# A change to a kernel

A Trainium2 kernel in raw Bass. Each change is traced through the code before it is run; then its result is given, and at the end why.

## The inputs

From the reference program:

~~~python
D_MODEL = 1024
BATCH = 1
SEQ = 1024
DEPTH = 2
CTX_LEN = 256
GRID_W = 64
NORM_EPS = 1e-6
MLSTM_WIDTH = 512
MLSTM_HEADS = 4
MLSTM_HEAD_DIM = MLSTM_WIDTH // MLSTM_HEADS
MLSTM_CHUNK = 64
RWKV_WIDTH = 512
RWKV_HEAD_DIM = 64
RWKV_HEADS = RWKV_WIDTH // RWKV_HEAD_DIM
RWKV_DECAY_LORA = 64
RWKV_ICLR_LORA = 64
RWKV_LN_EPS = 64e-5
HGRN_WIDTH = 512
HGRN_HEADS = 4
HGRN_CHUNK = 32
HYENA_WIDTH = 512
HYENA_BANDS = 16
HYENA_POS_DIM = 1 + 2 * HYENA_BANDS
HYENA_FILTER_HIDDEN = 64
HYENA_SIN_FREQ = 1.0
HYENA_FAST_DECAY = 0.3
HYENA_SLOW_DECAY = 1.5
HYENA_TARGET = 1e-2
HYENA_MOD_SHIFT = 0.05
EVEN_SPLITS = (MLSTM_WIDTH,) * 5 + (4 * MLSTM_HEADS,) + (RWKV_WIDTH,) * 4 + (2 * RWKV_DECAY_LORA, 2 * RWKV_ICLR_LORA)
EVEN_IN = sum(EVEN_SPLITS)
ODD_SPLITS = (HGRN_WIDTH,) * 5 + (HYENA_WIDTH,) * 4
ODD_IN = sum(ODD_SPLITS)
MIX_WIDTH_EVEN = MLSTM_WIDTH + RWKV_WIDTH
MIX_WIDTH_ODD = HGRN_WIDTH + HYENA_WIDTH
kernel_name = 'hybrid_mlstm_rwkv7_hgrn2_hyena_dit'
~~~

The reference program's inputs, by name, type and shape:

~~~text
x: float32 [1, 1024, 1024]
c: float32 [1, 1024]
ctx: float32 [1, 256, 1024]
c_ctx: float32 [1024]
l0_norm_g: float32 [1024]
l0_mod_w: float32 [1024, 3072]
l0_mod_b: float32 [3072]
l0_w_in: float32 [1024, 4880]
l0_w_out: float32 [1024, 1024]
l0_mlstm_conv_w: float32 [3, 1024]
l0_mlstm_gate_b: float32 [16]
l0_mlstm_norm_g: float32 [512]
l0_rwkv_mu: float32 [3, 512]
l0_rwkv_w0: float32 [2, 512]
l0_rwkv_w_up: float32 [2, 64, 512]
l0_rwkv_a0: float32 [2, 512]
l0_rwkv_a_up: float32 [2, 64, 512]
l0_rwkv_k_k: float32 [512]
l0_rwkv_k_a: float32 [512]
l0_rwkv_r_k: float32 [8, 64]
l0_rwkv_ln_w: float32 [512]
l0_rwkv_ln_b: float32 [512]
hgrn_lower_bounds: float32 [2, 512]
l1_norm_g: float32 [1024]
l1_mod_w: float32 [1024, 3072]
l1_mod_b: float32 [3072]
l1_w_in: float32 [1024, 4608]
l1_w_out: float32 [1024, 1024]
l1_hgrn_norm_g: float32 [512]
l1_hyena_short_w: float32 [3, 1536]
l1_hyena_short_b: float32 [1536]
l1_hyena_w1: float32 [33, 64]
l1_hyena_b1: float32 [64]
l1_hyena_w2: float32 [64, 64]
l1_hyena_b2: float32 [64]
l1_hyena_w3: float32 [64, 1024]
l1_hyena_bias: float32 [512]
final_norm_g: float32 [1024]
~~~

## The kernel

This version passes the check below. Parts that the changes do not touch are left out, as marked.

~~~python
from contextlib import ExitStack
import numpy as np
import concourse.bass as bass
from concourse import mybir
F32 = mybir.dt.float32
U32 = mybir.dt.uint32
ALU = mybir.AluOpType
ACT = mybir.ActivationFunctionType
AX = mybir.AxisListType
P = 128
D = 1024
KT = D // P
CTX, LAT = 256, 1024
TOK = CTX + LAT
TILES = TOK // P
CTX_TILES = CTX // P
W = 512
# ... lines 18 to 24 left out
R_HEADS, R_DIM, R_CHUNK = 8, 64, 64
# ... lines 26 to 38 left out
CONSTS, N_CONSTS = columns([("ident", 128), ("ones", 128), ("head_ones", 128), ("row2", 256)])
# ... lines 40 to 59 left out
class Program:
# ... lines 61 to 72 left out
        self.psum = ctx.enter_context(nc.psum_tensor("psum", [P, 8, BANK], F32))
# ... lines 74 to 91 left out
    def const(self, name, rows=P):
        at, width = CONSTS[name]
        return self.consts[0:rows, at:at + width]
# ... lines 95 to 106 left out
def stage_modulated_norm(p, x, hT, ahead):
    nc = p.nc
    SLOTS, GROUPS_OF_ROWS, LATE_TILES = 4, 4, 3
    MOD, TURNED = 0, 6
# ... lines 111 to 135 left out
    with ExitStack() as local:
# ... lines 137 to 144 left out
        with nc.Block() as block:
# ... lines 146 to 168 left out
            def _(pe):
# ... lines 170 to 175 left out
                def turn(i):
# ... lines 177 to 179 left out
                    for k in range(KT):
                        last = nc.tensor.transpose(p.psum[:, TURNED + k // 4, (k % 4) * P:(k % 4 + 1) * P],
                                                   xt[:, i % SLOTS, k * P:(k + 1) * P], p.const("ident"))
# ... lines 183 to 190 left out
                for c in range(WT):
                    last = nc.tensor.transpose(p.psum[:, MOD + 1, c * P:(c + 1) * P], rows[:, c * P:(c + 1) * P], p.const("ident"))
# ... lines 193 to 214 left out
            def _(dve):
# ... lines 216 to 224 left out
                def copy(i):
                    dve.wait_ge(turned, i + 1)
                    for half in range(2):
                        src = p.psum[:, TURNED + half, :].rearrange("p (k t) -> p k t", k=4)
                        k4 = slice(4 * half, 4 * half + 4)
                        last = nc.vector.tensor_copy(hT[:, k4, i * P:(i + 1) * P], src)
                    last.then_inc(copied, 1)
# ... lines 232 to 237 left out
                for i in range(early_tiles):
                    norm(i + 1)
                    copy(i)
# ... lines 241 to 247 left out
                copy(early_tiles)
# ... lines 249 to 261 left out
                for i in range(early_tiles + 1, TILES):
                    if i + 1 < TILES:
                        norm(i + 1)
                    copy(i)
# ... lines 266 to 269 left out
def stage_project(p, name, hT, w_dram, jobs, finish={}, silu={}, store={}, loads=(), save=None, lower={}, ahead=None, gate=None):
    nc = p.nc
    SLOTS = 2
    BANKS = 7 if gate else 8
# ... lines 274 to 432 left out
    before, here, after = taps
# ... lines 434 to 445 left out
def turned_tile(p, y, t, bank):
    for h in range(WT):
        last = p.nc.tensor.transpose(p.psum[:, bank, h * P:(h + 1) * P], y[:, t, h * P:(h + 1) * P], p.const("ident"))
    return last
def turned_chunks(p, y, t, bank):
    part = lambda q: slice(R_DIM * q, R_DIM * q + R_DIM)
    for c in range(2):
        for j in range(WT):
            to = slice(j * P + c * R_CHUNK, j * P + (c + 1) * R_CHUNK)
            for q in range(2):
                last = p.nc.tensor.matmul(p.psum[part(q), bank, to], y[part(1 - q), 2 * t + c, j, :],
                                          p.const("ident")[part(1 - q), part(1 - q)], start=True, stop=True)
# ... lines 458 to 503 left out
def const_rwkv():
    C = R_CHUNK
# ... lines 506 to 508 left out
        before = (s < t) if d == 0 else (s > t)
# ... lines 510 to 540 left out
def stage_mlstm(p, hT, w_in, qT, kT, v_aug, work, query_log, masks, cols, carry_wide, y, sums, taps, down, spill):
    nc = p.nc
    H, C, R = M_HEADS, M_CHUNK, GATE_ROWS
    BANKS, PIECES, GATE_BEATS, STEP_BEATS = 2, 4, 14, 6
# ... lines 545 to 556 left out
    N = len(steps)
# ... lines 558 to 560 left out
    LOGS, SCORES, INSIDE, SHARED, FILL = 0, 1, (2, 4), (4, 6), 6
# ... lines 562 to 570 left out
    BEATS = GATE_BEATS + STEP_BEATS * N
    due = [4 * (m + 1) if m < GATE_BEATS else
           4 * GATE_BEATS + (ends[-1] - 4 * GATE_BEATS) * (m + 1 - GATE_BEATS) // (STEP_BEATS * N) for m in range(BEATS)]
    ends_in = [min(m for m in range(BEATS) if due[m] >= end) for end in ends]
    with ExitStack() as local:
# ... lines 576 to 593 left out
        capped, weights, keys = (part_of_work(2, H, C) for _ in range(3))
        den = part_of_work(2, 3, H)
        chunked = lambda a: a.rearrange("r (c t) -> r c t", t=M_CHUNK)
        with nc.Block() as block:
# ... lines 598 to 605 left out
            def _(pe):
# ... lines 607 to 626 left out
                def turn_gates():
                    pe.wait_ge(sig["exps_ready"], 4)
                    for n, row in enumerate((key_log, query_scale, peak, key_scale)):
                        for c in range(TILES):
                            last = nc.tensor.transpose(p.psum[:, n, c * R:(c + 1) * R], row[:, c * P:(c + 1) * P],
                                                       p.const("ident")[0:R, 0:R])
# ... lines 633 to 648 left out
                def turn_keys(i):
# ... lines 650 to 652 left out
                    for h in range(H):
                        last = nc.tensor.transpose(turned_bank[:, h * P:(h + 1) * P], kT[:, h, c * C:(c + 1) * C], p.const("ident"))
# ... lines 655 to 680 left out
                def update(i):
                    d, c = steps[i]
                    pe.wait_ge(sig["scaled"], i + 1)
                    for h in range(H):
                        last = nc.tensor.matmul(head_of(SHARED, h), keys[:, i % 2, h, :], v_aug[:, c, h, :], start=True, stop=True)
# ... lines 686 to 693 left out
                for i in range(N):
# ... lines 695 to 698 left out
                    if i + 1 < N:
# ... lines 700 to 709 left out
            def _(act):
# ... lines 711 to 735 left out
                def scale_keys(i):
# ... lines 737 to 740 left out
                    for h in range(H):
                        nc.scalar.activation(keys[:, i % 2, h, :], turned_bank[:, h * P:(h + 1) * P], ACT.Copy,
# ... lines 743 to 774 left out
                for i in range(N):
# ... lines 776 to 781 left out
                    if i + 1 < N:
# ... lines 783 to 789 left out
                square(N - 1)
# ... lines 791 to 803 left out
            def _(dve):
# ... lines 805 to 918 left out
                for i in range(N):
# ... lines 920 to 923 left out
                    if i + 1 < N:
# ... lines 925 to 927 left out
                update_state(N - 1)
# ... lines 929 to 959 left out
def stage_gate_and_prepare(p, hT, free, w_in, y, sums, mix, spill, bonus_dram, operands, down, up, mix_k, chunk_decay):
# ... lines 961 to 964 left out
    PROJECT, TURN, RING, SMALL = 0, 2, 3, 7
# ... lines 966 to 997 left out
    with ExitStack() as local:
# ... lines 999 to 1004 left out
        queries, keys = (free[:, 2 * n * TOK:2 * (n + 1) * TOK].rearrange("p (c k t) -> p c k t", k=2, t=R_CHUNK) for n in (2, 3))
# ... lines 1006 to 1011 left out
        with nc.Block() as block:
# ... lines 1013 to 1035 left out
            def _(pe):
# ... lines 1037 to 1067 left out
                def sum_squares(j):
                    pe.wait_ge(sig["squares_ready"], j + 1)
                    for t in range(TILES):
                        last = nc.tensor.matmul(p.psum[:, SMALL, 2 * t:2 * t + 2], squares[:, t * P:(t + 1) * P],
                                                p.const("head_ones")[:, 0:P:R_DIM], start=True, stop=True)
                    last.then_inc(sig["norms_ready"], 1)
                def turn_inverse(j):
                    pe.wait_ge(sig["inverse_ready"], j + 1)
                    nc.tensor.transpose(p.psum[0:2 * TILES, SMALL, 0:P], norms[:, 2, :], p.const("ident")).then_inc(sig["inverse_turned"], 1)
                def spread_inverse(j):
# ... lines 1078 to 1080 left out
                    for g, (at, width) in enumerate(GROUPS):
                        bank = free_bank("spread", j, g)
                        for t in range(width // P):
                            last = nc.tensor.matmul(bank[:, t * P:(t + 1) * P], spread[:, at + t * P:at + (t + 1) * P],
                                                    inverse_rows[:, :], start=True, stop=True)
                        last.then_inc(sig["ring_ready"], 1)
                def sum_bonus(j):
                    pe.wait_ge(sig["products_ready"], j + 1)
                    for g in range(len(GROUPS)):
                        nc.tensor.matmul(free_bank("bonus", j, g), p.const("head_ones"), group(rate[:, 0, :], g),
                                         start=True, stop=True).then_inc(sig["ring_ready"], 1)
                def turn(t):
# ... lines 1093 to 1095 left out
                    for h in range(WT):
                        last = nc.tensor.transpose(p.psum[:, TURN, h * P:(h + 1) * P], y[:, t, h * P:(h + 1) * P], p.const("ident"))
# ... lines 1098 to 1123 left out
            def _(act):
# ... lines 1125 to 1154 left out
                def copy_inverse(j):
                    act.wait_ge(sig["inverse_turned"], j + 1)
                    nc.scalar.copy(inverse_rows[:, :], p.psum[0:2 * TILES, SMALL, 0:P]).then_inc(sig["inverse_copied"], 1)
# ... lines 1158 to 1163 left out
                def scale_turned(t):
# ... lines 1165 to 1167 left out
                    for h in range(WT):
                        nc.scalar.activation(mixT[:, t % 2, h, :], p.psum[:, TURN, h * P:(h + 1) * P], ACT.Identity,
# ... lines 1170 to 1201 left out
            def _(pool):
# ... lines 1203 to 1210 left out
                for s in range(LAST):
# ... lines 1212 to 1219 left out
                    if n < ITEMS and i == 3:
                        pool.wait_ge(sig["keys_ready"], n + 1)
                        store(1, n, keys)
# ... lines 1223 to 1232 left out
            def _(dve):
# ... lines 1234 to 1278 left out
                for s in range(LAST):
# ... lines 1280 to 1301 left out
                        nc.vector.tensor_tensor(queries[:, :, 0, :], chunked(kk[:, j % 2, :]), chunked(log_w[:, :]), ALU.mult).then_inc(sig["queries_ready"], 1)
                        nc.vector.tensor_copy(chunk_decay[:, d, j, :], chunked(grown[:, :])[:, :, R_CHUNK - 1 if d == 0 else 0])
                        nc.vector.tensor_tensor(queries[:, :, 1, :], chunked(grown[:, :]), chunked(r_in[:, :]), ALU.mult).then_inc(sig["queries_ready"], 1)
                    if item and i == 3:
                        if n:
                            dve.wait_ge(keys_stored, 48 * n)
                        dve.wait_ge(sig["keys_used"], n + 1)
                        nc.vector.tensor_tensor(keys[:, :, 1, :], chunked(rate[:, d, :]), chunked(decay[:, :]), ALU.mult)
                        nc.vector.scalar_tensor_tensor(keys[:, :, 0, :], chunked(product[:, :]), -1.0, chunked(decay[:, :]),
                                                       ALU.mult, ALU.mult).then_inc(sig["keys_ready"], 1)
                        dve.wait_ge(sig["keys_ready"], n + 1)
                        if d == 1:
                            then(nc.vector.tensor_tensor(rate[:, 0, :], rate[:, 0, :], rate[:, 1, :], ALU.add))
                            nc.vector.scalar_tensor_tensor(rate[:, 0, :], rate[:, 0, :], p.param("r_r_k", j), r_in[:, :],
                                                           ALU.mult, ALU.mult).then_inc(sig["products_ready"], 1)
                    u, odd = divmod(s - 3, 2)
                    if odd == 0 and 0 <= u < UNITS:
                        gate(u)
                    if item and i == 4 and d == 1 and j + 1 < R_PAIRS:
                        invert_norms(j + 1)
def stage_rwkv_scan(p, arena, operands, v_dram, vT, chunk_decay, y, next_weights):
    nc = p.nc
    C, J = R_CHUNK, R_PAIRS
    HALF = J * C
    TOP = R_LEVELS - 1
    steps = [(d, c) for d in range(2) for c in scan_order(d, R_CHUNKS, CTX // R_CHUNK)]
    N = len(steps)
    TURN_ROUND = N // 2
    direction = lambda b: steps[2 * b][0]
    B = N // 2
    SLOTS = R_RING
    p.begin_stage()
    next_loaded = p.semaphore("r_next_loaded")
    operands_loaded = p.semaphores("r_operands_loaded", SLOTS)
    v_loaded = p.semaphore("r_v_loaded")
    pads_cleared = p.semaphore("r_pads_cleared")
    products_ready = p.semaphore("r_products_ready")
    strict_ready = p.semaphore("r_strict_ready")
    products_read = p.semaphore("r_products_read")
    strict_read = p.semaphore("r_strict_read")
    level0_ready = p.semaphore("r_level0_ready")
    half_ready = p.semaphore("r_half_ready")
    half_copied = p.semaphore("r_half_copied")
    upper_ready = p.semaphore("r_upper_ready")
    upper_merged = p.semaphore("r_upper_merged")
    lower_turned = p.semaphore("r_lower_turned")
    keys_turned = p.semaphore("r_keys_turned")
    v_turned = p.semaphore("r_v_turned")
    keys_copied = p.semaphore("r_keys_copied")
    v_copied = p.semaphore("r_v_copied")
    rest_ready = p.semaphore("r_rest_ready")
    rest_copied = p.semaphore("r_rest_copied")
    pulled_ready = p.semaphore("r_pulled_ready")
    pulled_copied = p.semaphore("r_pulled_copied")
    u_summed = p.semaphore("r_u_summed")
    u_copied = p.semaphore("r_u_copied")
    update_ready = p.semaphore("r_update_ready")
    state_ready = p.semaphore("r_state_ready")
    outputs_ready = p.semaphore("r_outputs_ready")
    y_copied = p.semaphore("r_y_copied")
    chain = p.semaphore("dve_chain")
    masks_loaded = p.semaphore("r_masks_loaded")
    part = lambda q: slice(C * q, C * q + C)
    both = [(j, q) for j in range(J) for q in range(2)]
    with ExitStack() as local:
        sb = lambda name, shape: local.enter_context(nc.sbuf_tensor(f"r_{name}", shape, F32))
        window = arena[:, 0:SLOTS * 4 * J * C].rearrange("p (s o j k t) -> p s o j k t", s=SLOTS, o=2, j=J, k=2)
        queries, keys = (lambda s: window[:, s % SLOTS, 0]), (lambda s: window[:, s % SLOTS, 1])
        prod = sb("prod", [P, 2, 2, 2, J, 2 * C])
        strict_t = sb("strict_t", [P, 2, 2, J, C])
        inv = sb("inv", [P, 2, 2, 2, J // 2, C])
        lower = sb("lower", [P, 2, J, C])
        half = sb("half", [P, 2, J, C])
        rest, pulled = sb("rest", [P, J, C]), sb("pulled", [P, 2, J, C])
        k_tok = sb("k_tok", [P, 2, J, P])
        uv = sb("uv", [P, 2, 2, 2, J, C])
        state = sb("state", [P, J, C])
        own = sb("masks", [P, 2, R_MASKS])
        product_mask = lambda d, q: own[:, d, 2 * C * q:2 * C * (q + 1)].unsqueeze(1).broadcast_to([P, J, 2 * C])
        column = lambda d, n: own[:, d, n * C:(n + 1) * C].unsqueeze(1)
# ... lines 1382 to 1388 stand in the diff
        at = lambda lane, j: slice((lane * J + j) * C, (lane * J + j + 1) * C)
        flat = lambda a: a.rearrange("p l j n -> p (l j) n")
        fours = [(lane, jj) for lane in range(2) for jj in range(J // 2)]
        quarters = [(0, 0), (1, 1), (0, 1), (1, 0)]
        four = lambda lane, jj: lane * (J // 2) + jj
# ... lines 1394 to 1399 stand in the diff
                for s, (d, c) in enumerate(steps):
                    if s >= SLOTS:
                        sp.wait_ge(outputs_ready, s - SLOTS + 1)
                    sp.dma_start(window[:, s % SLOTS], operands[d, c]).then_inc(operands_loaded[s % SLOTS], 16)
                    k = s - TURN_ROUND
                    if 0 <= k < KT:
                        sp.dma_start(next_weights(k), p.dram["l1_mod_w"].rearrange("(p k) n -> p k n", k=KT)[:, k, 0:2 * D]
                                     ).then_inc(next_loaded, 16)
                    if s == 1:
                        sp.dma_start(own[:, :, :], p.dram["const_rwkv"].rearrange("p (d n) -> p d n", d=2)).then_inc(masks_loaded, 16)
                        for q, at in ((0, C), (1, 0)):
                            sp.dma_start(vT[part(q), :, at:at + TOK], v_dram[:, part(q), :].rearrange("k p t -> p k t")).then_inc(v_loaded, 16)
                sp.wait_ge(next_loaded, 16 * KT)
            @block.tensor
            def _(pe):
                def strict_products(b, lane):
                    s = 2 * b + lane
                    pe.wait_ge(operands_loaded[s % SLOTS], 16 * (s // SLOTS + 1))
                    if s:
                        pe.wait_ge(strict_read, s)
                    for j, q in both:
                        last = nc.tensor.matmul(bank(STRICT)[part(q), at(lane, j)], queries(s)[part(q), j, q, :],
                                                keys(s)[part(q), j, q, :], start=True, stop=True)
                    last.then_inc(strict_ready, 1)
                def products(b, lane):
# ... lines 1425 to 1432 stand in the diff
                        last = nc.tensor.matmul(bank(TURN + q)[:, j * P:(j + 1) * P], keys(s)[part(q), j, :, :],
# ... lines 1434 to 1446 stand in the diff
                    if s == 0:
# ... lines 1448 to 1457 stand in the diff
                def pull(b):
                    pe.wait_ge(v_copied, 2 * (b + 1))
                    pe.wait_ge(state_ready, 2 * b + 1)
                    for lane in range(2):
                        for j, q in both:
                            last = nc.tensor.matmul(bank(CHAIN)[part(q), at(lane, j)], prod[part(1 - q), b % 2, lane, q, j, part(q)],
                                                    uv[part(1 - q), b % 2, lane, q, j, :], start=True, stop=True)
                    last.then_inc(pulled_ready, 1)
                def begin_chunk(b, lane):
                    s = 2 * b + lane
                    pe.wait_ge(state_ready, s + 1)
                    pe.wait_ge(pulled_copied, b + 1)
                    for j, q in both:
                        last = nc.tensor.matmul(bank(CHAIN)[part(q), at(0, j)], queries(s)[part(q), j, q, :], state[part(q), j, :],
                                                start=True, stop=True)
                    last.then_inc(rest_ready, 1)
                def solve_chunk(b, lane):
                    s = 2 * b + lane
                    pe.wait_ge(rest_copied, s + 1)
                    pe.wait_ge(upper_merged, TOP * (b + 1))
                    for j, q in both:
                        last = nc.tensor.matmul(bank(CHAIN)[part(q), at(1, j)], own_inverse(b, lane, j, q), rest[part(q), j, :],
                                                start=True, stop=True)
                    last.then_inc(u_summed, 1)
                def update(b, lane):
                    s = 2 * b + lane
                    if s:
                        pe.wait_ge(y_copied, s)
                    for j, q in both:
                        nc.tensor.matmul(bank(OUT)[part(1 - q), at(0, j)], queries(s)[part(q), j, 1 - q, :], state[part(q), j, :],
                                         start=(j == 0), stop=False)
                    pe.wait_ge(keys_copied, s + 1)
                    pe.wait_ge(u_copied, s + 1)
                    for j, q in both:
                        last = nc.tensor.matmul(bank(CHAIN)[part(q), at(0, j)], k_tok[:, lane, j, part(q)],
                                                uv[:, b % 2, lane, q, j, :], start=True, stop=True)
                    last.then_inc(update_ready, 1)
                def end_outputs(b, lane):
                    for j, q in both:
                        last = nc.tensor.matmul(bank(OUT)[part(1 - q), at(0, j)], prod[:, b % 2, lane, q, j, part(1 - q)],
                                                uv[:, b % 2, lane, q, j, :], start=False, stop=(j == J - 1))
                    last.then_inc(outputs_ready, 1)
                def half_product(b, n):
                    if n == 1:
                        pe.wait_ge(strict_read, 2 * (b + 1))
                        pe.wait_ge(level0_ready, 2 * (b + 1))
                    if b or n > 1:
                        pe.wait_ge(upper_merged, TOP * b + n - 1)
                    for lane, jj in fours:
                        for q, r in quarters:
                            last = nc.tensor.matmul(pair_bank(q, lane, jj)[part(r)], strict_t[part(q), b % 2, lane, 2 * jj + r, :],
                                                    own_inverse(b, lane, 2 * jj + r, q), start=True, stop=True)
                    last.then_inc(half_ready, 1)
                def upper_product(b, n):
                    pe.wait_ge(lower_turned, TOP * b + n)
                    pe.wait_ge(half_copied, TOP * b + n)
                    for lane, jj in fours:
                        for q, r in quarters:
                            last = nc.tensor.matmul(pair_bank(q ^ r, lane, jj)[part(q)], lower[part(r), q ^ r, four(lane, jj), :],
                                                    half[part(r), q, four(lane, jj), :], start=True, stop=True)
                    last.then_inc(upper_ready, 1)
                for lane in range(2):
                    strict_products(0, lane)
                    products(0, lane)
                for b in range(B):
                    half_product(b, 1)
                    if b:
                        begin_chunk(b - 1, 0)
                    if b + 1 < B:
                        strict_products(b + 1, 0)
                    upper_product(b, 1)
                    if b:
                        solve_chunk(b - 1, 0)
                    turn_v(b, 0)
                    half_product(b, 2)
                    if b:
                        update(b - 1, 0)
                    upper_product(b, 2)
                    if b:
                        end_outputs(b - 1, 0)
                    if b + 1 < B:
                        products(b + 1, 0)
                    half_product(b, 3)
                    if b:
                        begin_chunk(b - 1, 1)
                    if b + 1 < B:
                        strict_products(b + 1, 1)
                    upper_product(b, 3)
                    if b:
                        solve_chunk(b - 1, 1)
                    turn_v(b, 1)
                    half_product(b, 4)
                    if b:
                        update(b - 1, 1)
                    upper_product(b, 4)
                    if b:
                        end_outputs(b - 1, 1)
                    if b + 1 < B:
                        products(b + 1, 1)
                    half_product(b, 5)
                    turn_keys(b)
                    upper_product(b, 5)
                    pull(b)
                for lane in range(2):
                    begin_chunk(B - 1, lane)
                    solve_chunk(B - 1, lane)
                    update(B - 1, lane)
                    end_outputs(B - 1, lane)
            @block.scalar
            def _(act):
                def copy_half(b, n):
                    act.wait_ge(half_ready, TOP * b + n)
                    if b or n > 1:
                        act.wait_ge(upper_ready, TOP * b + n - 1)
# ... lines 1572 to 1578 stand in the diff
                        last = nc.scalar.copy(uv[part(1 - q), b % 2, lane, q], paired(bank(TURN + 1))[part(1 - q), :, part(q)])
                    last.then_inc(v_copied, 1)
                def copy_pulled(b):
                    act.wait_ge(pulled_ready, b + 1)
                    if b:
                        act.wait_ge(rest_copied, 2 * b)
                    nc.scalar.copy(flat(pulled[:, :, :, :]), narrow(bank(CHAIN))).then_inc(pulled_copied, 1)
                def copy_u(b, lane):
                    act.wait_ge(u_summed, 2 * b + lane + 1)
                    for q in range(2):
                        last = nc.scalar.copy(uv[part(q), b % 2, lane, q], narrow(bank(CHAIN)[part(q), HALF:]))
                    last.then_inc(u_copied, 1)
                def copy_y(b, lane):
                    if direction(b) == 0:
                        act.wait_ge(outputs_ready, 2 * b + lane + 1)
                        nc.scalar.copy(y[:, steps[2 * b + lane][1]], narrow(bank(OUT)[:, 0:HALF])).then_inc(y_copied, 1)
                for b in range(B):
                    for lane in range(2):
                        copy_half(b, 1 + 2 * lane)
                        if b:
                            copy_u(b - 1, lane)
                        copy_v(b, lane)
                        copy_half(b, 2 + 2 * lane)
                        if b:
                            copy_y(b - 1, lane)
                    copy_half(b, 5)
                    copy_keys(b, 0)
                    copy_keys(b, 1)
                    copy_pulled(b)
                for lane in range(2):
                    copy_u(B - 1, lane)
                    copy_y(B - 1, lane)
            @block.gpsimd
            def _(pool):
                def begin_inverse(b, lane):
                    pool.wait_ge(products_read, 2 * (2 * b + lane + 1))
                    for q in range(2):
                        pairs = prod[part(q), b % 2, lane, q, :, part(q)].rearrange("p (j r) n -> p r j n", r=2)
                        last = nc.gpsimd.tensor_tensor(inv[part(q), b % 2, :, lane], pairs if q == 0 else pairs[:, ::-1],
                                                       identity[part(q)], ALU.add)
                    last.then_inc(level0_ready, 1)
                nc.gpsimd.memset(vT[part(0), :, 0:C], 0.0).then_inc(pads_cleared, 1)
                pool.wait_ge(pads_cleared, 1)
                nc.gpsimd.memset(vT[part(1), :, TOK:], 0.0).then_inc(pads_cleared, 1)
                pool.wait_ge(pads_cleared, 2)
                pool.wait_ge(masks_loaded, 16)
                for b in range(B):
                    if b >= 2:
                        pool.wait_ge(u_summed, 2 * (b - 1))
                    for lane in range(2):
                        begin_inverse(b, lane)
            @block.vector
            def _(dve):
                made = [0]
                def then(instruction):
                    made[0] += 1
                    instruction.then_inc(chain, 1)
                    dve.wait_ge(chain, made[0])
                def read_products(b, lane):
                    s = 2 * b + lane
                    dve.wait_ge(products_ready, s + 1)
                    if b >= 2:
                        dve.wait_ge(outputs_ready, s - 3)
                    for q in range(2):
                        nc.vector.tensor_tensor(prod[:, b % 2, lane, q], paired(bank(TURN + q)), product_mask(direction(b), q), ALU.mult).then_inc(products_read, 1)
                def read_strict(b, lane):
                    s = 2 * b + lane
                    dve.wait_ge(strict_ready, s + 1)
                    if b >= 2:
                        dve.wait_ge(half_ready, TOP * (b - 1))
                    nc.vector.tensor_tensor(strict_t[:, b % 2, lane], narrow(bank(STRICT)[:, lane * HALF:(lane + 1) * HALF]),
                                            strict(direction(b)), ALU.mult).then_inc(strict_read, 1)
                def turn_inverse(b, n):
                    if n == 1:
                        dve.wait_ge(level0_ready, 2 * (b + 1))
                    if b or n > 1:
                        dve.wait_ge(upper_merged, TOP * b + n - 1)
                    here = inv[:, b % 2].rearrange("p s l j n -> p s (l j) n")
                    nc.vector.transpose(lower[:, 0], here[:, 0])
                    for q in range(2):
# ... lines 1659 to 1664 left out
                def add_rest(b, lane):
# ... lines 1666 to 1670 left out
                    nc.vector.tensor_tensor(rest[:, :, :], pulled[:, lane], narrow(bank(CHAIN)[:, 0:HALF]), ALU.add).then_inc(rest_copied, 1)
                def update_state(b, lane):
# ... lines 1673 to 1677 left out
                    then(nc.vector.tensor_tensor(state[:, :, :], state[:, :, :], narrow(bank(CHAIN)[:, 0:HALF]), ALU.add))
                    nc.vector.tensor_tensor(
                        state[:, :, :], state[:, :, :], chunk_decay[:, d, :, c].unsqueeze(2).broadcast_to([P, J, C]), ALU.mult).then_inc(state_ready, 1)
                def add_y(b, lane):
                    if direction(b) == 1:
                        c = steps[2 * b + lane][1]
                        dve.wait_ge(outputs_ready, 2 * b + lane + 1)
                        nc.vector.tensor_tensor(y[:, c], y[:, c], narrow(bank(OUT)[:, 0:HALF]), ALU.add).then_inc(y_copied, 1)
# ... lines 1686 to 1726 left out
def stage_finish(p, y_chunks, bonus_dram, factor_dram, mix, weights, late, gate_dram, x, x_out, stored, next_gate_dram, hT):
    nc = p.nc
    H, SLOTS = R_HEADS, 3
    OUT, BONUS, BACK, NORM, MOD = 0, 4, 5, 6, 7
# ... lines 1731 to 1750 left out
    with ExitStack() as local:
# ... lines 1752 to 1775 left out
        with nc.Block() as block:
# ... lines 1777 to 1817 left out
            def _(pe):
                def turn_bonus(t):
# ... lines 1820 to 1822 left out
                    for c in range(2):
                        for j in range(WT):
                            to = slice((c * WT + j) * R_DIM, (c * WT + j + 1) * R_DIM)
                            for q in range(2):
                                last = nc.tensor.matmul(p.psum[part(1 - q), BONUS, to], bonus[part(q), t % SLOTS, j, c * R_CHUNK:(c + 1) * R_CHUNK],
                                                        p.const("ident")[part(q), part(q)], start=True, stop=True)
# ... lines 1829 to 1834 left out
                def products(t, ks):
                    for k in ks:
                        if t == 0:
                            pe.wait_ge(rows_loaded[k], 16)
                        for n in range(2):
                            last = nc.tensor.matmul(p.psum[:, OUT + 2 * (t % 2) + n, :], mixed[:, t % SLOTS, k, :],
# ... lines 1841 to 1850 left out
                def turn_low(t):
# ... lines 1852 to 1854 left out
                    for k in range(WT):
                        last = nc.tensor.transpose(p.psum[:, NORM, k * P:(k + 1) * P], normed[:, t % 2, k * P:(k + 1) * P], p.const("ident"))
                    last.then_inc(sig["low_turned"], 1)
                def turn_high(t):
                    pe.wait_ge(sig["low_copied"], t + 1)
                    for k in range(WT):
                        last = nc.tensor.transpose(p.psum[:, NORM, k * P:(k + 1) * P],
                                                   normed[:, t % 2, (WT + k) * P:(WT + k + 1) * P], p.const("ident"))
# ... lines 1863 to 1869 left out
                def turn_columns():
                    pe.wait_ge(sig["rows_ready"], SHIFT_SCALE)
                    for c in range(WT):
                        last = nc.tensor.transpose(p.psum[:, MOD, c * P:(c + 1) * P], rows[:, c * P:(c + 1) * P], p.const("ident"))
# ... lines 1874 to 1984 left out
            def _(dve):
# ... lines 1986 to 2008 left out
                def finish_rows(t):
# ... lines 2010 to 2013 left out
                    nc.vector.tensor_tensor(out, p.psum[:, OUT + 2 * (t % 2):OUT + 2 * (t % 2) + 2, :].rearrange("p b n -> p (b n)"),
# ... lines 2015 to 2197 left out
        before = (s < t) if d == 0 else (s > t)
# ... lines 2199 to 2202 left out
def stage_hgrn(p, arena, hT, w_dram, mix):
    nc = p.nc
    H, C, L = G_HEADS, G_CHUNK, G_LEVELS
    SLOTS, RING, BANKS, PIECES = TILES, 3, 3, 5
# ... lines 2207 to 2209 left out
    names = ("fill_ready", "fill_copied", "gate_ready", "k_ready", "floored", "logs_ready", "decay_ready", "gaps_ready", "exps_ready",
             "scaled", "scores_ready", "merged", "keys_turned", "keys_copied", "update_ready", "state_ready", "outputs_ready",
# ... lines 2212 to 2228 left out
        before = total
# ... lines 2230 to 2255 left out
    SCORES, KEYS, OUT, FILL = 0, 3, 4, 5
# ... lines 2257 to 2263 left out
    keys_bank, update_bank, out_bank = p.psum[:, KEYS, 0:P], p.psum[:, OUT, P:2 * P], p.psum[:, OUT, 0:P]
# ... lines 2265 to 2273 left out
    with ExitStack() as local:
# ... lines 2275 to 2285 left out
        keys = sb("keys", [P, 2, P])
# ... lines 2287 to 2291 left out
        with nc.Block() as block:
# ... lines 2293 to 2309 left out
            def _(pe):
                done = [0]
                def fill():
                    for f, (name, head, part, _) in enumerate(fills):
                        if f >= BANKS:
                            pe.wait_ge(sig["fill_copied"], f - BANKS + 1)
                        bank = p.psum[:, FILL + f % BANKS, :]
                        if name == "turn":
                            pe.wait_ge(sig["normed"], head + 1)
                            for t in range(4):
                                last = nc.tensor.transpose(bank[:, t * P:(t + 1) * P], y[:, head % 2, 4 * part + t, :], p.const("ident"))
# ... lines 2321 to 2326 left out
                        if name in ("v", "z"):
                            for t in range(*part):
                                for kk in range(KT):
                                    last = nc.tensor.matmul(bank[:, (t - part[0]) * P:(t - part[0] + 1) * P], hT[:, kk, t * P:(t + 1) * P],
# ... lines 2331 to 2335 left out
                        else:
                            first, width = part[:2]
                            for kk in range(KT):
                                last = nc.tensor.matmul(bank[:, 0:width], w[:, kk, :], hT[:, kk, first:first + width],
# ... lines 2340 to 2349 left out
                def scores(w, n, g):
# ... lines 2351 to 2354 left out
                    elif g == 0:
# ... lines 2356 to 2369 left out
                for s in range(LAST):
# ... lines 2371 to 2382 left out
                    if scan and i < SLOTS - 1:
                        if s > SLOTS:
                            pe.wait_ge(sig["keys_copied"], (SLOTS - 1) * u + i)
                        nc.tensor.transpose(keys_bank, k_decayed(u)[:, c * C:(c + 1) * C], p.const("ident")).then_inc(sig["keys_turned"], 1)
# ... lines 2387 to 2401 left out
                    if scan and i < SLOTS - 1:
                        number = (SLOTS - 1) * u + i
                        pe.wait_ge(sig["keys_copied"], number + 1)
# ... lines 2405 to 2408 left out
                        nc.tensor.matmul(update_bank, keys[:, i % 2, :], v[:, h % 2, c, :], start=True, stop=True).then_inc(sig["update_ready"], 1)
                fill_to(due[LAST])
            @block.scalar
            def _(act):
                def copy_fill(f):
                    name, head, part, _ = fills[f]
                    src = p.psum[:, FILL + f % BANKS, :]
                    if f == first_of[name, head] and head >= 2 and name != "turn":
# ... lines 2417 to 2419 left out
                        elif name == "q":
                            act.wait_ge(sig["scaled"], (L + 2) * (old + 2))
                            act.wait_ge(sig["scores_ready"], 2 * (L + 1) * (old + 2))
                        elif name == "v":
# ... lines 2424 to 2432 left out
                    elif name in ("v", "z"):
# ... lines 2434 to 2438 left out
                        nc.scalar.copy(dst, src[:, 0:tiles * P]).then_inc(sig["fill_copied"], 1)
                    else:
                        first, width = part[:2]
                        dst = q[:, head % 2, first - CTX:first - CTX + width] if name == "q" else gates[:, head % 2, int(name[-1]), first:first + width]
                        nc.scalar.copy(dst, src[:, 0:width]).then_inc(sig["fill_copied"], 1)
# ... lines 2444 to 2453 left out
                def take_exps(w, i):
# ... lines 2455 to 2463 left out
                    elif i == L + 1:
# ... lines 2465 to 2486 left out
                for s in range(LAST):
# ... lines 2488 to 2492 left out
                    if u >= 0 and i < SLOTS - 1:
# ... lines 2494 to 2497 left out
                        nc.scalar.copy(keys[:, i % 2, :], keys_bank).then_inc(sig["keys_copied"], 1)
# ... lines 2499 to 2511 left out
            def _(dve):
# ... lines 2513 to 2531 left out
                def gaps(w, i):
# ... lines 2533 to 2546 left out
                    elif i == L:
# ... lines 2548 to 2552 left out
                def scale(w, i):
# ... lines 2554 to 2565 left out
                    elif i == L:
# ... lines 2567 to 2689 left out
        before, here, after = (p.param("short_w", 3 * WT * tap + n) for tap in range(3))
# ... lines 2691 to 2693 left out
        last = nc.vector.scalar_tensor_tensor(o[:, 0:LAT - 1], r[:, 1:LAT], after, o[:, 0:LAT - 1], ALU.mult, ALU.add)
# ... lines 2695 to 2699 left out
def stage_hyena_inputs(p, hT, w_in, raw, uT, x0T, x1T, zT, hidden, w3, sums, differences, magnitudes):
# ... lines 2701 to 2707 left out
    JOBS, BANKS, FILTER = 4, 6, 6
# ... lines 2709 to 2731 left out
    with ExitStack() as local:
# ... lines 2733 to 2736 left out
        with nc.Block() as block:
# ... lines 2738 to 2764 left out
            def _(pe):
# ... lines 2766 to 2782 left out
                for u in range(JOBS * UNITS):
# ... lines 2784 to 2786 left out
                    elif j == 0:
# ... lines 2788 to 2875 left out
def stage_turn_u(p, uT, u_tok, x0T, zT):
# ... lines 2877 to 2880 left out
    with nc.Block() as block:
        @block.tensor
        def _(pe):
            for t in range(KT):
                at = slice((t % 2) * P, (t % 2 + 1) * P)
                for j in range(WT):
                    by_residue = uT[:, j, :].rearrange("p (n e) -> p e n", e=4)
                    last = nc.tensor.transpose(p.psum[:, t, j * P:(j + 1) * P], by_residue[:, t // 2, at], p.const("ident"))
                last.then_inc(turned, 1)
        @block.scalar
        def _(act):
            for t in range(KT):
                act.wait_ge(turned, t + 1)
                nc.scalar.copy(u_tok[:, t, :], p.psum[:, t, :]).then_inc(copied, 1)
# ... lines 2895 to 2897 left out
def stage_transforms(p, u_tok, sums, differences, magnitudes, uT, x0T, coefficients, work, spectra, mix):
    nc = p.nc
    HALF = W // 2
# ... lines 2901 to 2916 left out
    u_spectrum, k_spectrum = (spectra[:, i * 8 * HALF:(i + 1) * 8 * HALF].rearrange("p (m n) -> p m n", n=HALF) for i in range(2))
    work = work.rearrange("p (m n) -> p m n", n=HALF)
    folded = lambda i: coefficients[:, i * 8 * HALF:(i + 1) * 8 * HALF].rearrange("p (m n) -> p m n", n=HALF)
    factor_at = {(0, 0): 0, (1, 1): 1, (0, 1): 2, (1, 2): 3, (0, 2): 4, (1, 3): 5, (0, 3): 6, (1, 0): 7}
    with ExitStack() as local:
        sb = lambda name, shape: local.enter_context(nc.sbuf_tensor(f"t_{name}", shape, F32))
        matrix = sb("matrix", [P, 2, 2, LAT])
        u_second, k_second = sb("u_second", [P, 2, BANK]), sb("k_second", [P, 4, HALF])
        norm = sb("norm", [P, 2, WT])
        with nc.Block() as block:
# ... lines 2927 to 2940 left out
            def _(pe):
                for j in range(WT):
                    last = nc.tensor.matmul(p.psum[:, 4, j:j + 1], magnitudes[:, j * P:(j + 1) * P], p.const("ones")[:, 0:1],
# ... lines 2944 to 2950 left out
                for i, (h, g) in enumerate(STEPS):
                    channels = slice(h * HALF, (h + 1) * HALF)
# ... lines 2953 to 2955 left out
                    for part, order in ((0, (0, 1, 2, 3)), (1, (1, 0, 3, 2))):
                        for n, r in enumerate(order):
                            last = residue_sum(0, part, (r,), u_tok, p.psum[:, 2 * part + n // 2, n % 2 * HALF:(n % 2 + 1) * HALF], channels)
# ... lines 2959 to 2963 left out
                    for half in range(2):
                        if half:
                            pe.wait_ge(loaded[1], 16 * (i + 1))
                        for part, taps in ((0, sums), (1, differences)):
                            for n in range(2):
                                residues = ((0, 2), (1, 3))[n ^ part]
                                last = residue_sum(half, part, residues, taps, p.psum[:, 4 + 2 * half + part, n * HALF:(n + 1) * HALF], channels)
                        last.then_inc(k_ready, 1)
                def way_back(h, jj, odd, g):
                    for b in range(2):
                        r = 2 * b + odd
                        for part in range(2):
                            last = nc.tensor.matmul(p.psum[:, 4 * h + 2 * jj + b, odd * HALF:(odd + 1) * HALF],
                                                    folded(2 * h + g)[:, factor_at[part, r], jj * P:(jj + 1) * P],
                                                    matrix[:, g, part, r * HALF:(r + 1) * HALF],
# ... lines 2979 to 2997 left out
            def _(act):
                for i in range(len(STEPS)):
# ... lines 3000 to 3002 left out
                    nc.scalar.copy(u_second[:, :, :], p.psum[:, 1:4:2, :]).then_inc(u_copied, 1)
# ... lines 3004 to 3006 left out
                    nc.scalar.copy(k_second[:, :, :], p.psum[:, 4:8, HALF:]).then_inc(k_copied, 1)
            @block.vector
            def _(dve):
# ... lines 3010 to 3023 left out
                for i in range(len(STEPS)):
# ... lines 3025 to 3033 left out
                    both(taps[:, :, :, 0, :], taps[:, :, :, 1, :], quads(p.psum[:, 4:8, 0:HALF]), quads(k_second[:, :, :])).then_inc(k_taken, 1)
# ... lines 3035 to 3150 left out
~~~

## The check

Each version is built for the chip and then run in the instruction-level simulator with its race detector on. The run must end, and the outputs must be finite and agree with the reference within bounds. A version can fail by a data race, a semaphore race, a deadlock, NaN or inf, wrong values, a read of memory that it has not written, or a refusal by the build. The simulator fills memory that was never written with NaN and refuses most reads of bytes that still belong to an earlier tile.

## Change 1, to the kernel above

~~~diff
--- before.py
+++ after.py
@@ -1382,7 +1382,7 @@
         strict = lambda d: column(d, 4).broadcast_to([P, J, C])
         added_to_pairs = lambda d, n: column(d, 5 + n).unsqueeze(1).bitcast(U32).broadcast_to([P, 2, J, C])
         identity = column(0, 5 + R_LEVELS).unsqueeze(1).broadcast_to([P, 2, J // 2, C])
-        PAIR, LOWER, TURN, STRICT, CHAIN, OUT = 0, 2, 3, 5, 6, 7
+        PAIR, KEYS, TURN, STRICT, CHAIN, OUT = 0, 2, 3, 5, 6, 7
         bank = lambda b: p.psum[:, b, :]
         narrow = lambda a: a.rearrange("p (j n) -> p j n", n=C)
         paired = lambda a: a.rearrange("p (j n) -> p j n", n=P)
@@ -1394,6 +1394,10 @@
         own_inverse = lambda b, lane, j, q: inv[part(q), b % 2, (j % 2) ^ q, lane, j // 2, :]
         pair_bank = lambda which, lane, jj: bank(PAIR + which)[:, four(lane, jj) * C:(four(lane, jj) + 1) * C]
         pair_banks = p.psum[:, PAIR:PAIR + 2, 0:HALF]
+        turned_key = lambda lane, j: bank(KEYS)[:, j * P:(j + 1) * P] if lane == 0 else (
+            bank(PAIR + j // 2)[:, HALF + j % 2 * P:HALF + (j % 2 + 1) * P])
+        turned_keys = (paired(bank(KEYS)).rearrange("p (h j) n -> p h j n", h=2),
+                       p.psum[:, PAIR:PAIR + 2, HALF:2 * HALF].rearrange("p h (j n) -> p h j n", n=P))
         with nc.Block() as block:
             @block.sync
             def _(sp):
@@ -1425,8 +1429,6 @@
                     s = 2 * b + lane
                     if s:
                         pe.wait_ge(products_read, 2 * s)
-                    if lane == 0 and b >= 2:
-                        pe.wait_ge(keys_copied, 2 * (b - 1))
                     if b:
                         pe.wait_ge(v_copied, 2 * (b - 1) + 1 + lane)
                     for j, q in both:
@@ -1434,13 +1436,12 @@
                                                 queries(s)[part(q), j, :, :], start=True, stop=True)
                     last.then_inc(products_ready, 1)
                 def turn_keys(b):
-                    pe.wait_ge(v_copied, 2 * (b + 1))
                     for lane in range(2):
                         s = 2 * b + lane
-                        pe.wait_ge(products_read, min(4 * (b + 1) + 3 + lane, 2 * N))
+                        if b:
+                            pe.wait_ge(keys_copied, 2 * (b - 1) + 1 + lane)
                         for j in range(J):
-                            last = nc.tensor.transpose(bank(TURN + lane)[:, j * P:(j + 1) * P],
-                                                       keys(s)[:, j].rearrange("p k t -> p (k t)"), p.const("ident"))
+                            last = nc.tensor.transpose(turned_key(lane, j), keys(s)[:, j].rearrange("p k t -> p (k t)"), p.const("ident"))
                         last.then_inc(keys_turned, 1)
                 def turn_v(b, lane):
                     s, c = 2 * b + lane, steps[2 * b + lane][1]
@@ -1448,10 +1449,8 @@
                         pe.wait_ge(v_loaded, 32)
                         pe.wait_ge(pads_cleared, 2)
                     pe.wait_ge(products_read, min(4 * (b + 1) + 2 * lane, 2 * N))
-                    if lane == 1:
+                    if s:
                         pe.wait_ge(v_copied, s)
-                    elif b:
-                        pe.wait_ge(keys_copied, 2 * b)
                     for j in range(J):
                         last = nc.tensor.transpose(bank(TURN + 1)[:, j * P:(j + 1) * P], vT[:, j, c * C:c * C + 2 * C], p.const("ident"))
                     last.then_inc(v_turned, 1)
@@ -1572,7 +1571,7 @@
                     nc.scalar.copy(half[:, :, :, :].rearrange("p q f n -> p q (f n)"), pair_banks).then_inc(half_copied, 1)
                 def copy_keys(b, lane):
                     act.wait_ge(keys_turned, 2 * b + lane + 1)
-                    nc.scalar.copy(k_tok[:, lane], paired(bank(TURN + lane))).then_inc(keys_copied, 1)
+                    nc.scalar.copy(k_tok[:, lane].rearrange("p (h j) n -> p h j n", h=2), turned_keys[lane]).then_inc(keys_copied, 1)
                 def copy_v(b, lane):
                     act.wait_ge(v_turned, 2 * b + lane + 1)
                     for q in range(2):
~~~

### Trace

1. The diff, hunk by hunk.
 - Bank names: `LOWER` (2) becomes `KEYS` (2). PAIR is 0 and 1, TURN 3 and 4, STRICT 5, CHAIN 6, OUT 7.
 - New `turned_key` and `turned_keys`: lane 0 is in bank 2, lane 1 in columns 256..511 of banks 0 and 1.
 - `products`: the wait on `keys_copied` goes.
 - `turn_keys`: the waits on `v_copied` and `products_read` go, a wait on `keys_copied` comes, and the destination changes.
 - `turn_v`: the `keys_copied` wait goes, and `v_copied >= s` now holds for every s > 0.
 - `copy_keys`: new source and a four-dimensional destination view of `k_tok`.

2. Shapes. C is 64 and J is 4 (`R_HEADS` 8, in pairs), so HALF is 256. For lane 1, `turned_key` gives j=0 bank 0 columns 256..383, j=1 bank 0 384..511, j=2 bank 1 256..383, j=3 bank 1 384..511. `turned_keys[1]` is `[P, 2, 2, 128]` over the same columns, with h = j // 2. `k_tok[:, lane]` as `p (h j) n` with h=2 matches. Lane 0 is bank 2 in the order j = 2h + j'. Each transpose stays in one bank, and ACT reads PSUM and writes SBUF, both legal. The shapes and the order of the keys close.

3. Bank 2. Does anything else use it? No printed line of this stage names LOWER or bank 2; `nc.vector.transpose(lower[:, 0], here[:, 0])` is SBUF to SBUF. Lines 1659 to 1664 are left out, so a hidden use of the name cannot be excluded. For reuse, `turn_keys(b)` lane 0 waits `keys_copied >= 2(b-1)+1`: b=1 waits 1, which is `copy_keys(0, 0)`. That orders the bank.

4. TURN banks without keys. Can `products` overwrite values not yet read? `products(b+1, lane)` waits `products_read >= 2s` and `v_copied >= 2b+1+lane`. With b=0, lane 0: s=2, so 4 reads and one v copy, exactly `copy_v(0, 0)`. Lane 1: s=3, so 6 and 2. `turn_v(0, 1)` waits `products_read >= 6`, meaning `products(1, 0)` has been read, and `v_copied >= 1`. `turn_v(1, 0)` has s=2 and waits `products_read >= 8` and `v_copied >= 2`. At the last b the minimum is 2N = 4B, the total of the increments. Banks 3 and 4 are ordered by those waits.

5. Could the new waits hang? `turn_keys(b)` needs at most `keys_copied` 2b, given by ACT at the end of trip b-1. Before it ACT needs `half_ready` 5b, `upper_ready` 5b-1 and `keys_turned` 2b (taking TOP as 5), all issued by PE earlier. `upper_product(b, 5)` needs `copy_half(b, 5)`, which stands ahead of `copy_keys` on ACT and needs only `half_product(b, 5)`. No cycle closes.

6. `k_tok` and the operand window. `update(b-1, 1)` reads `k_tok[:, 1]` before `turn_keys(b)` in PE order, and the Trainium skill on TensorE says matmuls complete in program order. `copy_keys(b, 1)` waits for `keys_turned` 2b+2, after that read. The window slot of s is reloaded only after `outputs_ready` s+1, which follows `turn_keys`. Both close.

7. Banks 0 and 1, bytes first. `pair_bank` uses columns `four * 64`, with four in 0..3, so 0..255; keys use 256..511. The bytes are disjoint. `start=True` in a pair product clears written bits across the bank, not data, and the keys never accumulate, so their values survive. The accumulation question closes.

8. Banks 0 and 1, engines. The Trainium skill on PSUM says two different engines may not access one bank and 32-partition quadrant at the same time, even at disjoint columns, and asks for guarding by bank rather than address. PE order at the end of trip b is `half_product(b, 5)`, `turn_keys(b)`, `upper_product(b, 5)`. ACT has `copy_half(b, 5)`, then `copy_keys(b, 0)`, `copy_keys(b, 1)`.
 What keeps lane 1 of `turn_keys(0)` off `copy_half(0, 5)`? ACT passes `half_ready >= 5` as soon as the fifth half product ends and reads `p.psum[:, 0:2, 0:256]` on all partitions. PE goes on to four transposes into bank 2 and then four into banks 0 and 1. At b=0 `turn_keys` has no wait at all. At b=1 it waits `keys_copied >= 2`, an event of the trip before. No `half_copied` wait stands between them. PE writes and the ACT read of banks 0 and 1 are unordered.

9. The other side. `upper_product(0, 5)` waits `lower_turned >= 5` and `half_copied >= 5`. The latter comes from `copy_half(0, 5)`, after which ACT still has to run both `copy_keys`. Nothing makes PE wait for `keys_copied` 2 before writing columns 0..255 of banks 0 and 1 on all quadrants. ACT meanwhile reads bank 2 and then columns 256..511 of banks 0 and 1. This pair is unordered as well, on every trip.

10. Does a later wait cover it? `half_product(1, 1)` waits `upper_merged >= 5`, a DVE event. The printed PE waits contain `keys_copied` only in `turn_keys` and `update`. `update(0, 0)` waits `keys_copied >= 1`, but in trip 1 it comes after that trip's first two half products and first upper product. `pull(0)` waits `v_copied` and `state_ready`. The DVE merge after `upper_ready` 5 reads pair values by its role; its waits are left out, so its conflict with `copy_keys` stays open and is not needed.

11. Did the old placement have this exposure? Keys were in banks 3 and 4, and the removed waits `products_read` and `v_copied` kept readers of those banks away, while `keys_copied` in `products` and `turn_v` kept later writers away. Other banks of this stage show the same care: `strict_products` waits `strict_read >= s` although its lanes use disjoint halves of bank 5. So the sharing of banks 0 and 1 is new and lost its guards.

12. Weighing. Key order, byte ranges, TURN reuse and wait counts hold, and no deadlock appears. The first fault met is in trip 0: lane 1 key transposes against `copy_half(0, 5)` in banks 0 and 1, followed by `upper_product(0, 5)` against `copy_keys(0, 1)`. Neither is ordered by a semaphore. Because the bytes are disjoint, only a comparison by bytes alone would let the version through with right values. The check names a PSUM bank conflict as a data race, so that is the likely report.

Verdict before the run: it fails with a data race (chance of passing: 11 in 100).

### Result

The version failed with a data race.

~~~text
PsumBankConflict: PSUM bank conflict (core 0): Activation READ(psum) and the earlier PE WRITE(psum) both use PSUM bank 0, partitions 0-31, and nothing orders them: the earlier instruction is PE instruction #1954 and engine Activation is only synchronized with PE instructions through #1948.
Prior Instruction I-5224 :  PE Matmult out=[dt.float32@psum_set+384:[[4096, 128], [1, 128]]] in=[dt.float32@consts_set:[[640, 128], [1, 128]], dt.float32@arena_set+1664:[[20480, 128], [1, 128]]] start_tensor_calc=True stop_tensor_calc=True is_transpose=True tile_size=(128, 128) tile_position=(0, 0) 
Current Instruction I-12006 : ACT TensorCopy wait:S[r_upper_ready_7]>=4 out=[dt.float32@r_half_set:[[512, 128], [1, 512]]] in=[dt.float32@psum_set:[[4096, 128], [512, 2], [1, 256]]]  update:S[r_half_copied_7]++1
~~~

## Trying a fix

Step 8 found this. The message's PE #1954, `psum_set+384`, is lane 1, j=1 in bank 0; ACT I-12006, waiting `r_upper_ready_7` at 4, is `copy_half(0, 5)`, synchronized only through #1948. Lane 1 needs a bank apart from PAIR; bank 2, reused after lane 0's copy, also cures step 9.

~~~diff
--- before.py
+++ after.py
@@ -1395,8 +1395,5 @@
         pair_bank = lambda which, lane, jj: bank(PAIR + which)[:, four(lane, jj) * C:(four(lane, jj) + 1) * C]
         pair_banks = p.psum[:, PAIR:PAIR + 2, 0:HALF]
-        turned_key = lambda lane, j: bank(KEYS)[:, j * P:(j + 1) * P] if lane == 0 else (
-            bank(PAIR + j // 2)[:, HALF + j % 2 * P:HALF + (j % 2 + 1) * P])
-        turned_keys = (paired(bank(KEYS)).rearrange("p (h j) n -> p h j n", h=2),
-                       p.psum[:, PAIR:PAIR + 2, HALF:2 * HALF].rearrange("p h (j n) -> p h j n", n=P))
+        turned_keys = paired(bank(KEYS))
         with nc.Block() as block:
             @block.sync
@@ -1439,8 +1436,8 @@
                     for lane in range(2):
                         s = 2 * b + lane
-                        if b:
-                            pe.wait_ge(keys_copied, 2 * (b - 1) + 1 + lane)
+                        if s:
+                            pe.wait_ge(keys_copied, s)
                         for j in range(J):
-                            last = nc.tensor.transpose(turned_key(lane, j), keys(s)[:, j].rearrange("p k t -> p (k t)"), p.const("ident"))
+                            last = nc.tensor.transpose(turned_keys[:, j, :], keys(s)[:, j].rearrange("p k t -> p (k t)"), p.const("ident"))
                         last.then_inc(keys_turned, 1)
                 def turn_v(b, lane):
@@ -1572,5 +1569,5 @@
                 def copy_keys(b, lane):
                     act.wait_ge(keys_turned, 2 * b + lane + 1)
-                    nc.scalar.copy(k_tok[:, lane].rearrange("p (h j) n -> p h j n", h=2), turned_keys[lane]).then_inc(keys_copied, 1)
+                    nc.scalar.copy(k_tok[:, lane], turned_keys).then_inc(keys_copied, 1)
                 def copy_v(b, lane):
                     act.wait_ge(v_turned, 2 * b + lane + 1)
~~~

Bank 2 then has one writer and one reader, taking turns through `keys_turned` and `keys_copied >= s`. Banks 0 and 1 hold only pair products, as before the change, and TURN stays free of keys. The new wait inside a trip needs `copy_keys(b, 0)`, which follows `copy_half(b, 5)`; that needs only fifth half and fourth upper products, already issued by PE, so no cycle closes. A hazard from the removed TURN waits could still show, but the printed counts cover it. Chance of passing: 91 in 100.

The patched version passed the check.

The patched code puts no key in banks 0 and 1, and the pass shows that the order over bank 2 suffices in the simulator; the patched version was not run on a chip. It cures the fault. It gives up lane 1's transposes overlapping lane 0's copy. "Lane 1 needs a bank apart from PAIR" is too strong: waits on `half_copied` before lane 1 and on `keys_copied` before `upper_product(b, 5)` would order the shared banks.

## Why change 1 failed

The deciding rule is that a bank and quadrant, not bytes, must be guarded between engines; it stands in the message and in the Trainium skill's page on PSUM. Before the change the keys stood in the TURN banks, behind the waits that the change removed.

A run on a chip would be exposed whenever the two accesses overlap in time: that page reports a collision error for a TensorE write against a ScalarE read, disjoint columns included, and mostly wrong data for the reader. Not run on a chip.

The trace in hindsight. Step 8 decided it, and steps 7 and 8 hold. Step 12 is wrong in one sentence: the check as printed lists a data race but does not name a PSUM bank conflict as one; it is the result that counts this conflict as a data race. Step 5 is wrong where it says that `copy_half(b, 5)` "needs only `half_product(b, 5)`": it also waits for the fourth upper product. PE issues that earlier, so no cycle follows.

Step 9's second pair is real in the code, but the message stops at the first. The patched version has neither pair, since lane 1 keys are in bank 2.

Step 3 left lines 1659 to 1664 open; the pass with the keys of both lanes in bank 2 leaves no sign of a hidden user. Step 10 left the DVE merge against `copy_keys` open. The result does not settle that pair for the failing version; in the patched version `copy_keys` no longer reads the pair banks.

To carry over. When a change parks a second tenant in unused columns of a PSUM bank, list every engine access to that bank by either tenant. For each pair on different engines that shares a 32-partition quadrant, find an order through semaphores, direct or by a chain of waits, however disjoint the columns are.
